# A change to a kernel

A Trainium2 kernel in raw Bass. Each change is traced through the code before it is run; then its result is given, and at the end why.

## The inputs

From the reference program:

~~~python
D_MODEL = 1024
BATCH = 1
SEQ = 1024
DEPTH = 1
BRANCH_WIDTH = D_MODEL // 2
HEAD_DIM = 64
N_BRANCH = 4
CONV_WIDTH_A = BRANCH_WIDTH
CONV_K = 3
NSA_HEADS = BRANCH_WIDTH // HEAD_DIM
NSA_KV_GROUPS = 2
NSA_REP = NSA_HEADS // NSA_KV_GROUPS
NSA_WIDTH = NSA_HEADS * HEAD_DIM
KV_WIDTH = NSA_KV_GROUPS * HEAD_DIM
CMP_BLOCK = 32
CMP_STRIDE = 16
SLC_BLOCK = 64
SLC_TOPN = 16
WIN = 512
Q_BLOCK = 128
NEG = -1e30
FORCE = 1e6
POOL_WINDOWS = (2, 4, 8, 16)
POOL_GROUPS = len(POOL_WINDOWS)
POOL_GROUP_DIM = BRANCH_WIDTH // POOL_GROUPS
POOL_WIDTH = BRANCH_WIDTH
SGU_CHUNK = 128
SGU_GROUPS = 4
SGU_WIDTH = BRANCH_WIDTH
SGU_GROUP_DIM = SGU_WIDTH // SGU_GROUPS
D_FF = 2816
FF_CONV_K = 3
RMS_EPS = 1e-6
IN_SPLITS = (CONV_WIDTH_A, CONV_WIDTH_A, CONV_WIDTH_A, NSA_WIDTH, 6 * KV_WIDTH, 3 * NSA_HEADS,
             POOL_WIDTH, 2 * SGU_WIDTH, N_BRANCH * D_MODEL)
N_IN = sum(IN_SPLITS)
kernel_name = 'hybrid_gated_parallel_mixer'
_drawn_inputs = setup_inputs
def setup_inputs(seed: int = 0) -> dict:
    key = jax.random.key(seed)
    k = jax.random.split(key, 20)
    f32 = jnp.float32
    nrm = lambda kk, shape: jax.random.normal(kk, shape, f32)
    L = DEPTH
    return {
        'x': nrm(k[0], (BATCH, SEQ, D_MODEL)),
        'norm1_g': 1.0 + 0.1 * nrm(k[1], (L, D_MODEL)),
        'w_in': nrm(k[2], (L, D_MODEL, N_IN)) * D_MODEL ** -0.5,
        'conv_a_w': nrm(k[3], (L, CONV_K, CONV_WIDTH_A)) * CONV_K ** -0.5,
        'qk_norm_g': 1.0 + 0.1 * nrm(k[4], (L, 4, HEAD_DIM)),
        'cmp_pe': 0.5 * nrm(k[5], (L, 2, CMP_BLOCK, HEAD_DIM)),
        'cmp_w1': nrm(k[6], (L, 2, CMP_BLOCK * HEAD_DIM, HEAD_DIM)) * (CMP_BLOCK * HEAD_DIM) ** -0.5,
        'cmp_w2': nrm(k[7], (L, 2, HEAD_DIM, HEAD_DIM)) * HEAD_DIM ** -0.5,
        'pool_w': nrm(k[8], (L, POOL_GROUPS, POOL_GROUP_DIM, POOL_GROUP_DIM)) * POOL_GROUP_DIM ** -0.5,
        'pool_scale': 1.0 + 0.1 * nrm(k[9], (L, POOL_WIDTH)),
        'sgu_norm_g': 1.0 + 0.1 * nrm(k[10], (L, SGU_WIDTH)),
        'sgu_w': nrm(k[11], (L, SGU_GROUPS, SGU_CHUNK, SGU_CHUNK)) * SGU_CHUNK ** -0.5,
        'sgu_b': 1.0 + 0.1 * nrm(k[12], (L, SGU_GROUPS, SGU_CHUNK)),
        'w_branch': nrm(k[13], (L, N_BRANCH, BRANCH_WIDTH, D_MODEL)) * BRANCH_WIDTH ** -0.5,
        'w_o': nrm(k[14], (L, D_MODEL, D_MODEL)) * D_MODEL ** -0.5,
        'norm2_g': 1.0 + 0.1 * nrm(k[15], (L, D_MODEL)),
        'w_up': nrm(k[16], (L, D_MODEL, 2 * D_FF)) * D_MODEL ** -0.5,
        'conv_ff_w': nrm(k[17], (L, FF_CONV_K, D_FF)) * FF_CONV_K ** -0.5,
        'w_down': nrm(k[18], (L, D_FF, D_MODEL)) * D_FF ** -0.5,
    }
def setup_inputs(seed=0):
    import zlib
    import numpy as np
    out = dict(_drawn_inputs(seed))
    spreads = {}
    factors = {'qk_norm_g': 8.0, 'sgu_norm_g': 2.76}
    for name, (base, spread) in spreads.items():
        noise = np.random.default_rng([zlib.crc32(name.encode()), seed]).standard_normal(out[name].shape)
        drawn = base * np.exp(spread * noise) if base else spread * noise
        out[name] = __import__('jax').numpy.asarray(drawn.astype(out[name].dtype))
    for name, factor in factors.items():
        out[name] = (out[name] * factor).astype(out[name].dtype)
    return out
~~~

## The kernel

This version passes the check below. Parts that the changes do not touch are left out, as marked.

~~~python
from contextlib import ExitStack
import numpy as np
import concourse.bass as bass
from concourse import mybir
ALU = mybir.AluOpType
ACT = mybir.ActivationFunctionType
F32 = mybir.dt.float32
F32R = mybir.dt.float32r
BF16 = mybir.dt.bfloat16
AX = mybir.AxisListType.X
P = 128
S = 1024
DM = 1024
BW = 512
HD = 64
GROUPS = 2
REP = 4
# ... lines 18 to 22 left out
EPS = 1e-6
NEG = -1e30
POOL_WINDOWS = (2, 4, 8, 16)
TT = S // P
KT = DM // P
BK = BW // P
# ... lines 29 to 37 left out
COL_GATE = COL_KV + 6 * KV
COL_POOL = COL_GATE + 3 * GROUPS * REP
COL_SGU = COL_POOL + BW
# ... lines 41 to 55 left out
class Chain:
    def __init__(self, eng, sem):
        self.eng, self.sem, self.n, self.base, self.at = eng, sem, 0, 0, 0
# ... lines 59 to 64 left out
        ins.then_inc(self.sem, 1)
        self.n += 1
    def wait(self):
        self.eng.wait_ge(self.sem, self.base + self.n)
# ... lines 69 to 75 stand in the diff
def after(eng, semaphore, base, n):
    if n > 0:
        eng.wait_ge(semaphore, base + n)
# ... lines 79 to 117 left out
        for n, last in enumerate(last_unit):
# ... lines 119 to 129 left out
def build(nc, x, norm1_g, w_in, conv_a_w, qk_norm_g, cmp_pe, cmp_w1, cmp_w2, pool_w, pool_scale,
# ... lines 131 to 141 left out
    with ExitStack() as ctx:
        def place(name, at_kb, shape, dt):
            return nc.alloc_sbuf_tensor_at(name, shape, dt, offset=SBUF_BASE + int(at_kb * KB))
        def sem(name):
            return ctx.enter_context(nc.semaphore(name))
        actT_h = place("actT_h", 0, [P, KT, S], F32R)
        actT_l = place("actT_l", 32, [P, KT, S], F32R)
        outb_h = place("outb_h", 64, [P, BK, S], F32R)
        outb_l = place("outb_l", 80, [P, BK, S], F32R)
        x_in = place("x_in", 64, [P, TT, DM], F32)
        w1 = place("w1", 72, [P, 2, L16, HD], F32)
        kcT = place("kcT", 88, [P, 2, S], F32)
        raw = place("raw", 96, [P, 2, 1024], F32)
# ... lines 155 to 163 left out
        qT = place("qT", 146, [P, REP, S], F32R)
        kAB = place("kAB", 162, [P, 4, S], F32R)
# ... lines 166 to 169 left out
        junk = place("junk", 162, [P, DM], F32)
# ... lines 171 to 176 left out
        ck2 = place("ck2", 187.25, [CW, HD], F32)
        ckd = place("ckd", 187.5, [CW, 2, 2, HD], F32)
        ring_h = place("ring_h", 104, [P, 2, 1024], F32R)
# ... lines 180 to 199 stand in the diff
        sgu_sq = place("sgu_sq", 200, [P, BW], F32)
        sgu_g = place("sgu_g", 160, [P, BW], F32)
        sgu_bias = place("sgu_bias", 162, [P, BK, P], F32)
# ... lines 203 to 205 left out
        sgu_u = place("sgu_u", 168, [P, BK, S], F32)
        sgu_vh = place("sgu_vh", 152, [P, 2, BW], F32R)
        sgu_vl = place("sgu_vl", 156, [P, 2, BW], F32R)
# ... lines 209 to 218 left out
        ffc = place("ffc", 88, [P, 2, S], F32)
# ... lines 220 to 239 left out
        ssq = small("ssq", [P, TT])
# ... lines 241 to 251 left out
        va = place("va", 202.25, [P, 4, TT], F32)
# ... lines 253 to 258 left out
        bank = ctx.enter_context(nc.psum_tensor("bank", [P, 8, HALF], F32))
        flat = bank[:, :, :].rearrange("p b n -> p (b n)")
        x_loaded = [sem(f"x_loaded{t}") for t in range(TT)]
# ... lines 262 to 267 left out
        sq_done = sem("sq_done")
# ... lines 269 to 317 left out
        mm_done = sem("mm_done")
        freed = sem("freed")
        sig_done = sem("sig_done")
        acc_done = sem("acc_done")
        convc_done = sem("convc_done")
        obh_done = sem("obh_done")
        obl_done = sem("obl_done")
        poolw_loaded = sem("poolw_loaded")
# ... lines 326 to 328 left out
        poolp_done = sem("poolp_done")
# ... lines 330 to 333 left out
        v_mm = sem("v_mm")
        gelu_done = sem("gelu_done")
        sguc_loaded = sem("sguc_loaded")
        sguw_masked = sem("sguw_masked")
        va_done = sem("va_done")
        vr_done = sem("vr_done")
# ... lines 340 to 344 left out
        vsl_done = sem("vsl_done")
        mix_mm = sem("mix_mm")
        mix_done = sem("mix_done")
# ... lines 348 to 354 stand in the diff
        ffc_done = sem("ffc_done")
        silu_done = sem("silu_done")
        ffh_done = sem("ffh_done")
# ... lines 358 to 366 left out
        w_in_k = w_in[0].rearrange("(k p) n -> p k n", p=P)
# ... lines 368 to 384 left out
        def _(sp):
            sp.dma_start(x_in[:, 0, :], x[0, 0:P, :]).then_inc(x_loaded[0], 16)
            sp.dma_start(norm1_b[:, :], norm1_g[0].partition_broadcast(P)).then_inc(norm_loaded, 16)
            for at, src, n in ((C_CA, conv_a_w[0].rearrange("j c -> (j c)"), 3 * BK),
                               (C_CF, conv_ff_w[0].rearrange("j c -> (j c)"), 3 * FT), (C_PS, pool_scale[0], BK)):
                sp.dma_start(chan_rows[at:at + n, :], src.rearrange("(k p) -> k p", p=P)).then_inc(const_loaded, 16)
# ... lines 391 to 393 left out
            for t in range(1, TT):
                sp.dma_start(x_in[:, t, :], x[0, t * P:(t + 1) * P, :]).then_inc(x_loaded[t], 16)
            sp.dma_start(gains[:, :, :].rearrange("p a d -> p (a d)"),
                         qk_norm_g[0].rearrange("a d -> (a d)").partition_broadcast(P)).then_inc(const2_loaded, 16)
            sp.dma_start(w2[:, :, :], cmp_w2[0].rearrange("j d e -> d j e")).then_inc(const2_loaded, 16)
            for g in range(GROUPS):
                if g:
                    sp.wait_ge(wpl_done, g * (SPLITS - len(POOL_SPLITS)))
                    sp.wait_ge(wpl_pool, g * len(POOL_SPLITS))
                for c in SPLIT_ORDER:
                    if c < 2:
                        sp.dma_start(raw_piece(c), w_in_k[:, 4 * c:4 * c + 4, COL_Q + g * QW:COL_Q + (g + 1) * QW]).then_inc(wp_loaded[c], 16)
                    elif c < 6:
                        if g and c == 2:
                            sp.wait_ge(qkT_done, g * TT)
# ... lines 409 to 413 left out
                    else:
                        sp.dma_start(graw[:, :, :], w_in_k[:, :, COL_GATE + g * GW:COL_GATE + (g + 1) * GW]).then_inc(wp_loaded[c], 16)
                if g == 0:
                    sp.wait_ge(xn_done, 4)
# ... lines 418 to 422 left out
            sp.wait_ge(wpl_done, GROUPS * (SPLITS - len(POOL_SPLITS)))
            def load(m, slot, dst, src):
                sp.wait_ge(pl_done, m + 1)
                sp.sem_inc(passed, 1)
                sp.dma_start(dst, src).then_inc(piece_loaded[slot], 16)
            def ring_piece(slot, k=KT):
                return raw[:, slot, 0:k * P].rearrange("p (k n) -> p k n", k=k)
            def load_merge(b, turn, m0):
# ... lines 431 to 433 left out
                for a in range(2):
                    load(turn * 4 + (m0 + 2 * a), 0, ring_piece(0), w_in_k[:, :, bass.ds(g0[a], P)])
                    load(turn * 4 + (m0 + 2 * a + 1), 1, ring_piece(1, BK), wb[:, :, bass.ds(y0[a], P)])
            def sp_value(v):
                return v if isinstance(v, int) else sp.snap(v)
            with sp.Fori(0, KT // 2) as t:
                load_merge(1, t, PIECE["merge1"])
            for c in range(3 * BK):
                col = (BW, 2 * BW, 0)[c % 3] + (c // 3) * P
# ... lines 443 to 454 stand in the diff
                load(PIECE["u"] + c, c % 2, ring_piece(c % 2), w_in_k[:, :, COL_SGU + c * P:COL_SGU + (c + 1) * P])
            with sp.Fori(0, KT // 2) as t:
                load_merge(3, t, PIECE["merge3"])
            for c in range(KT):
                load(PIECE["wo"] + c, c % 2, raw[:, c % 2, :], w_o[0, c * P:(c + 1) * P, :])
            sp.wait_ge(mgl_done, 1)
# ... lines 461 to 468 stand in the diff
                for c in range(4):
                    load(t * 4 + (PIECE["ff"] + c), c % 2, ring_piece(c % 2),
                         w_up[0].rearrange("(k p) n -> p k n", p=P)[:, :, bass.ds(cols[c], P)])
                for a in range(2):
                    sp.wait_ge(wdl_done, t * 2 + (a + 1))
                    sp.dma_start(wd_raw[:, a, :], w_down[0].rearrange("r n -> (r n)")[bass.ds(rows[a], P * DM)].rearrange("(p n) -> p n", p=P)).then_inc(wd_loaded[a], 16)
            for t in range(TT):
                sp.wait_ge(d_done, 2 + (FT // 2 - 1) * TT + t + 1)
                sp.dma_start(out[0, t * P:(t + 1) * P, :], x2[:, t, :]).then_inc(out_done, 16)
            sp.wait_ge(out_done, 16 * TT)
        @block.gpsimd
        def _(pool):
# ... lines 481 to 500 left out
            with pool.Fori(0, GROUPS) as g:
                for m, c in enumerate(POOL_SPLITS):
                    pool.wait_ge(wp_loaded[c], g * (16 * SPLIT_DMAS[c]) + 16 * SPLIT_DMAS[c])
                    pool.sem_inc(passed, 1)
# ... lines 505 to 509 left out
                for slot in slots:
# ... lines 511 to 520 left out
                    if slot["sum"] is not None:
                        i = slot["sum"]
                        pool.wait_ge(gated, g * NT + 3 * i + 3)
                        o = [o_gated[:, (3 * i + b) % 4, :] for b in range(3)]
                        nc.gpsimd.tensor_tensor(o[0], o[0], o[1], ALU.add).then_inc(pool_chain, 1)
# ... lines 526 to 535 stand in the diff
            pool.dma_start(sgu_w32[:, :, :], sgu_w[0].rearrange("g t s -> t g s")).then_inc(sguc_loaded, 16)
            pool.wait_ge(sguc_loaded, 48)
            nc.gpsimd.affine_select(out=sgu_w32[:, :, :], in_=sgu_w32[:, :, :], compare_op=ALU.is_ge, fill=0.0,
# ... lines 539 to 549 stand in the diff
                    act.wait_ge(xT_done, t)
                    nc.scalar.activation(actT_h[:, :, (t - 1) * P:t * P], turned_tile(0, t - 1), ACT.Copy).then_inc(xh_done, 1)
            with act.Fori(0, GROUPS) as g:
                for c in SPLIT_ORDER:
# ... lines 554 to 565 left out
                for t in range(TT + 1):
# ... lines 567 to 574 left out
                    if t < TT:
                        act.wait_ge(qa_done, g * TT + t + 1)
                        nc.scalar.activation(qr[:, :], qa[:, :], ACT.Sqrt).then_inc(qr_done, 1)
# ... lines 578 to 629 left out
            def high(m, slot, dst, src):
                act.wait_ge(piece_loaded[slot], (m // 2) * 16 + 16 if isinstance(m, int) else m)
                nc.scalar.activation(dst, src, ACT.Copy).then_inc(ph_done, 1)
            def high_ring(turn, per, m, c, slot):
# ... lines 634 to 645 stand in the diff
            high_ring(0, 4, 0, 0, 0)
            with act.Fori(0, KT // 2) as t:
                merge(1, t, PIECE["merge1"], CHUNK["merge1"], 0)
            for c in range(3 * BK):
                m, ck_ = PIECE["conv"] + c, CHUNK["conv"] + c
                high_ring(0, 4, m + 1, ck_ + 1, (c + 1) % 2)
                q = c // 3
                if c % 3 == 0:
                    act.wait_ge(mm_done, 2 + ck_ + 1)
                    if q >= 2:
                        act.wait_ge(freed, 4 + ck_ - 6 + 2)
                    nc.scalar.activation(conv_c[:, q % 2, :], flat[:, (ck_ % 4) * 1024:(ck_ % 4 + 1) * 1024], ACT.Copy).then_inc(convc_done, 1)
# ... lines 658 to 665 stand in the diff
                act.wait_ge(pooly_mm, q + 1)
                nc.scalar.activation(outb_h[:, q, :], flat[:, (2 + q % 2) * 1024:(3 + q % 2) * 1024], ACT.Copy,
# ... lines 668 to 680 stand in the diff
                act.wait_ge(poold_done, q + 1)
# ... lines 682 to 698 stand in the diff
                high_ring(0, 4, m + 1, ck_ + 1, (q + 1) % 2)
                act.wait_ge(mm_done, 2 + ck_ + 1)
                nc.scalar.activation(sgu_u[:, q, :], flat[:, (ck_ % 4) * 1024:(ck_ % 4 + 1) * 1024], ACT.Gelu).then_inc(u_done, 1)
            act.wait_ge(swT_done, 1)
            nc.scalar.activation(sgu_wh[:, :, :], bank[:, 4, :].rearrange("p (g t) -> p g t", g=BK), ACT.Copy).then_inc(swh_done, 1)
            act.wait_ge(acc_done, 2 + 3 * KT)
            act.wait_ge(vn_done, TT)
            for t in range(TT + 1):
                if t < TT:
                    if t >= 2:
                        act.wait_ge(mix_mm, t - 1)
                    nc.scalar.activation(sgu_vh[:, t % 2, :], sgu_v[:, t, :], ACT.Copy).then_inc(vsh_done, 1)
# ... lines 711 to 714 left out
            with act.Fori(0, KT // 2 - 1) as t:
                merge(3, t, PIECE["merge3"], CHUNK["merge3"], 3 * KT)
            merge(3, KT // 2 - 1, PIECE["merge3"], CHUNK["merge3"], 3 * KT, last=True)
            act.wait_ge(mm_done, 2 + CHUNK["ff"])
            for k in range(KT):
                act.wait_ge(acc_done, 2 + 3 * KT + k + 1)
                nc.scalar.activation(actT_h[:, k, :], merged[:, k, :], ACT.Copy).then_inc(mgh_done, 1)
                high(PIECE["wo"] + k, k % 2, wo_h[:, k, :], raw[:, k % 2, :])
            high_ring(0, 4, PIECE["ff"], CHUNK["ff"], 0)
            def sum_of_squares(t):
                act.wait_ge(x2_done, t + 1)
                if t:
                    act.wait_ge(sq_done, TT + t)
                nc.scalar.activation(junk2[:, :], x2[:, t, :], ACT.Square, accum_out=ssq[:, t:t + 1]).then_inc(sq_done, 1)
            def root(t0, t1, count):
                act.wait_ge(xa_done, TT + count)
                nc.scalar.activation(x2a[:, 1, t0:t1], x2a[:, 0, t0:t1], ACT.Sqrt).then_inc(xr_done, 1)
# ... lines 732 to 734 left out
            for t in range(TT):
# ... lines 736 to 739 left out
                nc.scalar.activation(actT_h[:, :, t * P:(t + 1) * P], turned_tile(4, t), ACT.Copy).then_inc(xh_done, 1)
            def ff(turn, last=False):
                m0, c0 = PIECE["ff"], CHUNK["ff"]
                for a in range(2):
                    high_ring(turn, 4, m0 + 2 * a + 1, c0 + 2 * a + 1, 1)
                    act.wait_ge(mm_done, turn * 4 + (2 + c0 + 2 * a + 1))
# ... lines 746 to 756 left out
                    act.wait_ge(freed, turn * 4 + (4 + c0 + 2 * a + 2))
# ... lines 758 to 763 left out
        def _(dve):
            ch = Chain(dve, dve_chain)
            def inverse_root(a, root, y, t, n, root_done, count):
                dve.wait_ge(root_done, count)
                ch.link(nc.vector.reciprocal(y, root))
                ch.link(nc.vector.tensor_tensor(t, y, y, ALU.mult))
                ch.link(nc.vector.tensor_tensor(t, t, a, ALU.mult))
                ch.link(nc.vector.tensor_scalar(t, t, -0.5, 1.5, ALU.mult, ALU.add))
                ch.link(nc.vector.tensor_tensor(y, y, t, ALU.mult))
            dve.sem_inc(freed, 4)
            dve.sem_inc(pl_done, 2)
            dve.sem_inc(wdl_done, 2)
            dve.sem_inc(acc_done, 2)
            dve.sem_inc(d_done, 2)
# ... lines 778 to 781 left out
            for t in range(TT + 2):
                xs = xa[:, t % 2, :]
                if t < TT:
                    dve.wait_ge(sq_done, t + 1)
                    nc.vector.tensor_scalar(xs[:, 0:1], ssq[:, t:t + 1], 1.0 / DM, EPS, ALU.mult, ALU.add).then_inc(xa_done, 1)
# ... lines 787 to 808 left out
            with dve.Fori(0, GROUPS) as g:
# ... lines 810 to 814 left out
                for t in range(TT + 1):
                    if t < TT:
# ... lines 817 to 827 left out
                        nc.vector.tensor_scalar(qa[:, :], qt[:, :], 1.0 / HD, EPS, ALU.mult, ALU.add).then_inc(qa_done, 1)
# ... lines 829 to 852 left out
                def compressed(step):
                    if step == 1:
# ... lines 855 to 861 left out
                        nc.vector.tensor_scalar(qa[0:NCMP, 0:1], qt[0:NCMP, 0:1], 1.0 / HD, EPS, ALU.mult, ALU.add).then_inc(c_dve, 1)
# ... lines 863 to 875 left out
                last = None
                for slot in slots:
                    for at, n, r0, heads, c, w in slot["pieces"]:
                        dve.wait_ge(rows_done, g * PIECES + at + 1)
                        after(dve, shift_done, g * NT, n - MAXIMA + 1)
                        nc.vector.tensor_reduce(nmx[:, n % MAXIMA, c // HALF, r0:r0 + heads],
                                                bank[:, at % 2, 0:heads * w].rearrange("p (r n) -> p r n", r=heads),
                                                AX, ALU.max, negate=True).then_inc(max_done, 1)
# ... lines 884 to 889 left out
                    last = slot["unit"]
# ... lines 891 to 913 left out
                ch.leave(GROUPS)
            def low(turn, per, m, dst, src, hi):
                dve.wait_ge(ph_done, turn * per + (m + 1))
# ... lines 917 to 927 stand in the diff
                        o = sig[:, a, h * HALF:(h + 1) * HALF]
                        nc.vector.tensor_tensor(o, o, bank[:, 2 * (2 * a + 1) + h, :], ALU.mult).then_inc(freed, 1)
                    dve.wait_ge(freed, turn * 4 + (4 + c0 + 2 * a + 2))
                    dst = merged[:, bass.ds(turn * 2 + a, 1), :].rearrange("p a n -> p (a n)")
                    if b == 1:
                        nc.vector.tensor_copy(dst, sig[:, a, :]).then_inc(acc_done, 1)
                    else:
                        nc.vector.tensor_tensor(dst, dst, sig[:, a, :], ALU.add).then_inc(acc_done, 1)
            def own(semaphore, value):
                dve.wait_ge(semaphore, value)
            low_ring(0, 0, 0)
            with dve.Fori(0, KT // 2) as t:
                merge(1, t, PIECE["merge1"], CHUNK["merge1"], 0)
            ch.link(nc.vector.memset(conv_u[:, :, 0:2], 0.0))
            for c in range(3 * BK):
                m, ck_ = PIECE["conv"] + c, CHUNK["conv"] + c
                q = c // 3
                low_ring(0, m + 1, (c + 1) % 2)
                ps = flat[:, (ck_ % 4) * 1024:(ck_ % 4 + 1) * 1024]
                u_, o_ = conv_u[:, q % 2, :], conv_o[:, q % 2, :]
                if c % 3 == 1:
                    dve.wait_ge(convc_done, q + 1)
                    dve.wait_ge(mm_done, 2 + ck_ + 1)
                    for h in range(2):
                        nc.vector.tensor_tensor(u_[:, 2 + h * HALF:2 + (h + 1) * HALF], conv_c[:, q % 2, h * HALF:(h + 1) * HALF],
                                                ps[:, h * HALF:(h + 1) * HALF], ALU.mult).then_inc(freed, 1)
                    own(freed, 4 + ck_ + 1)
                    taps = [chan[:, C_CA + j * BK + q:C_CA + j * BK + q + 1] for j in range(3)]
                    if q >= 2:
                        dve.wait_ge(obl_done, q - 1)
                    ch.link(nc.vector.tensor_scalar(o_, u_[:, 0:S], taps[0], None, ALU.mult))
                    ch.link(nc.vector.scalar_tensor_tensor(o_, u_[:, 1:S + 1], taps[1], o_, ALU.mult, ALU.add))
                    ch.link(nc.vector.scalar_tensor_tensor(o_, u_[:, 2:S + 2], taps[2], o_, ALU.mult, ALU.add))
                if c % 3 == 2:
                    dve.wait_ge(mm_done, 2 + ck_ + 1)
# ... lines 963 to 972 stand in the diff
                ch.link(nc.vector.tensor_scalar(pool_inv[:, q, :], pool_t16[:, :], float(w), None, ALU.min))
            ch.link(nc.vector.reciprocal(pool_inv[:, :, :], pool_inv[:, :, :]))
            ch.link(nc.vector.memset(pool_p[:, :, 0:16], 0.0))
            ch.link(nc.vector.memset(pool_s[:, :, 0:16], 0.0))
            def pool_low(q):
                dve.wait_ge(obh_done, BK + q + 1)
                nc.vector.scalar_tensor_tensor(outb_l[:, q, :], flat[:, (2 + q % 2) * 1024:(3 + q % 2) * 1024],
# ... lines 980 to 994 stand in the diff
                    ch.link(nc.vector.tensor_tensor(nxt[:, 16:], cur_[:, 16:], cur_[:, 16 - shift:S + 16 - shift], ALU.add))
                    cur_, shift, k = nxt, shift * 2, k + 1
                p_ = pool_p[:, q % 2, 16:]
                if q >= 1:
                    dve.wait_ge(pooldl_done, q)
                ch.link(nc.vector.scalar_tensor_tensor(pool_d[:, :], cur_[:, 16:], 1.0 / w, p_, ALU.mult, ALU.subtract))
                ch.link(nc.vector.tensor_tensor(pool_t16[:, :], cur_[:, 16:32], pool_inv[:, q, :], ALU.mult))
# ... lines 1002 to 1025 stand in the diff
                dve.sem_inc(freed, 1)
            dve.wait_ge(swh_done, 1)
            nc.vector.tensor_tensor(sgu_wl[:, :, :], bank[:, 4, :].rearrange("p (g t) -> p g t", g=BK),
                                    sgu_wh[:, :, :].bitcast(F32), ALU.subtract).then_inc(swl_done, 1)
            own(vn_done, TT)
            for t in range(TT + 1):
                if t < TT:
                    dve.wait_ge(vsh_done, t + 1)
                    nc.vector.tensor_tensor(sgu_vl[:, t % 2, :], sgu_v[:, t, :], sgu_vh[:, t % 2, :].bitcast(F32),
                                            ALU.subtract).then_inc(vsl_done, 1)
                if t >= 1:
                    k, o = t - 1, sgu_m[(t - 1) % 2][:, :, :]
                    dve.wait_ge(mix_mm, k + 1)
                    if k >= 2:
                        own(obl_done, 2 * BK + k - 1)
                    ch.link(nc.vector.tensor_tensor(o, bank[:, 6 + k % 2, :].rearrange("p (g t) -> p g t", g=BK),
                                                    sgu_bias[:, :, :], ALU.add))
                    nc.vector.tensor_tensor(o, o, sgu_u[:, :, k * P:(k + 1) * P], ALU.mult).then_inc(mix_done, 1)
                    dve.wait_ge(obh_done, 2 * BK + k + 1)
                    nc.vector.tensor_tensor(outb_l[:, :, k * P:(k + 1) * P], o, outb_h[:, :, k * P:(k + 1) * P].bitcast(F32),
                                            ALU.subtract).then_inc(obl_done, 1)
            with dve.Fori(0, KT // 2 - 1) as t:
                merge(3, t, PIECE["merge3"], CHUNK["merge3"], 3 * KT)
            merge(3, KT // 2 - 1, PIECE["merge3"], CHUNK["merge3"], 3 * KT, last=True)
            own(acc_done, 2 + 4 * KT)
            for k in range(KT):
                dve.wait_ge(mgh_done, k + 1)
                nc.vector.tensor_tensor(actT_l[:, k, :], merged[:, k, :], actT_h[:, k, :].bitcast(F32), ALU.subtract).then_inc(mgl_done, 1)
                low(0, 4, PIECE["wo"] + k, wo_l[:, k, :], raw[:, k % 2, :], wo_h[:, k, :])
            low_ring(0, PIECE["ff"], 0)
            def normed(t):
                if t >= 2:
                    dve.wait_ge(xT_done, TT + t - 1)
# ... lines 1059 to 1065 stand in the diff
            def second_norm(t0, t1, count):
                dve.wait_ge(sq_done, TT + t1)
                nc.vector.tensor_scalar(x2a[:, 0, t0:t1], ssq[:, t0:t1], 1.0 / DM, EPS, ALU.mult, ALU.add).then_inc(xa_done, 1)
                inverse_root(x2a[:, 0, t0:t1], x2a[:, 1, t0:t1], x2a[:, 2, t0:t1], x2a[:, 3, t0:t1], t1 - t0, xr_done, TT + count)
# ... lines 1070 to 1075 left out
            for t in range(TT):
# ... lines 1077 to 1083 left out
                nc.vector.tensor_tensor(actT_l[:, :, cols], turned_tile(4, t), actT_h[:, :, cols].bitcast(F32),
                                        ALU.subtract).then_inc(xl_done, 1)
            ch.link(nc.vector.memset(ffg[:, :, 0:2], 0.0))
            def add_down(turn):
                for t in range(TT):
                    dve.wait_ge(d_mm, (turn - 1) * TT + (t + 1))
                    nc.vector.tensor_tensor(x2[:, t, :], x2[:, t, :], flat[:, (2 + t % 2) * 1024:(3 + t % 2) * 1024],
                                            ALU.add).then_inc(d_done, 1)
            def ff(turn, last=False):
                m0, c0 = PIECE["ff"], CHUNK["ff"]
                for a in range(2):
                    low_ring(turn, m0 + 2 * a + 1, 1)
                    dve.wait_ge(gcopy_done, turn * 2 + (a + 1))
                    dve.sem_inc(freed, 1)
# ... lines 1098 to 1103 left out
                    nc.vector.scalar_tensor_tensor(o_, g_[:, 2:S + 2], taps[2], o_, ALU.mult, ALU.add).then_inc(ffc_done, 1)
# ... lines 1105 to 1114 left out
                    dve.wait_ge(mm_done, turn * 4 + (2 + c0 + 2 * a + 2))
                    nc.vector.tensor_tensor(o_, o_, flat[:, 1024:2048], ALU.mult).then_inc(freed, 1)
# ... lines 1117 to 1127 left out
        def _(pe):
# ... lines 1129 to 1142 left out
            with pe.Fori(0, GROUPS) as g:
# ... lines 1144 to 1151 left out
                for t in range(TT):
# ... lines 1153 to 1155 left out
                    for k in range(KT):
# ... lines 1157 to 1161 left out
                        first, last = k == 0, k == KT - 1
# ... lines 1163 to 1178 left out
                def compressed(step, part=None):
# ... lines 1180 to 1187 left out
                    elif step == 1:
                        pe.wait_ge(c_act, g * 3 + 1)
                        pe.wait_ge(const2_loaded, 32)
                        pe.sem_inc(passed, 1)
# ... lines 1192 to 1194 left out
                    else:
                        pe.wait_ge(c_dve, g * 3 + 3)
                        pe.sem_inc(passed, 1)
# ... lines 1198 to 1220 left out
                def scores(u, n, j):
# ... lines 1222 to 1226 left out
                    if kind == "cmp":
                        pe.sem_inc(passed, 1)
# ... lines 1229 to 1241 left out
                def values(u, n, j):
# ... lines 1243 to 1246 left out
                    pe.sem_inc(passed, 1)
# ... lines 1248 to 1259 left out
                for slot in slots:
# ... lines 1261 to 1272 left out
                    if slot["turn"] is not None:
# ... lines 1274 to 1276 left out
                        pe.sem_inc(passed, 1)
# ... lines 1278 to 1301 left out
                return ins
            def chunk(turn, m, c, slot, k_tiles, ah, al, tile, normed_tiles=False):
                pe.wait_ge(pl_done, turn * 4 + (2 + m + 1))
# ... lines 1305 to 1313 stand in the diff
            pe.sem_inc(mm_done, 2)
            with pe.Fori(0, KT // 2) as t:
                merge(t, PIECE["merge1"], CHUNK["merge1"], 0)
            for c in range(3 * BK):
                chunk(0, PIECE["conv"] + c, CHUNK["conv"] + c, c % 2, KT, actT_h, actT_l, (CHUNK["conv"] + c) % 4)
            with pe.Fori(0, KT // 2) as t:
                merge(t, PIECE["merge0"], CHUNK["merge0"], BK)
            def pool_product(q):
# ... lines 1322 to 1328 stand in the diff
                    cols = slice(h * HALF, (h + 1) * HALF)
                    o = bank[:, 2 * (2 + q % 2) + h, :]
                    nc.tensor.matmul(o, pool_wh[:, q, :], pool_dh[:, cols], start=True, stop=False)
# ... lines 1332 to 1357 stand in the diff
            pe.wait_ge(sguw_masked, 1)
            pe.wait_ge(freed, 4 + CHUNK["merge3"])
            for g4 in range(BK):
# ... lines 1361 to 1374 left out
            with pe.Fori(0, KT // 2) as t:
                merge(t, PIECE["merge3"], CHUNK["merge3"], 2 * BK + TT)
# ... lines 1377 to 1384 left out
            for k in range(KT):
                pe.wait_ge(mgl_done, k + 1)
                pe.wait_ge(pl_done, 2 + PIECE["wo"] + k + 1)
                if k == 0:
                    pe.wait_ge(freed, 4 + CHUNK["ff"])
# ... lines 1390 to 1418 left out
            def ff(turn):
                m0, c0 = PIECE["ff"], CHUNK["ff"]
                for c in range(4):
                    if not (isinstance(turn, int) and turn == 0 and c < 2):
                        pe.wait_ge(freed, turn * 4 + (4 + c0 + c - 1))
# ... lines 1424 to 1448 left out
~~~

## The check

Each version is built for the chip and then run in the instruction-level simulator with its race detector on. The run must end, and the outputs must be finite and agree with the reference within bounds. A version can fail by a data race, a semaphore race, a deadlock, NaN or inf, wrong values, a read of memory that it has not written, or a refusal by the build. The simulator fills memory that was never written with NaN and refuses most reads of bytes that still belong to an earlier tile.

## Change 1, to the kernel above

~~~diff
--- before.py
+++ after.py
@@ -69,7 +69,7 @@
     def link(self, ins):
         self.mark(ins)
         self.wait()
-STAGES = (("merge1", 16, 16), ("conv", 12, 12), ("merge0", 16, 16), ("pool", 4, 4), ("v", 4, 0), ("merge2", 16, 16),
+STAGES = (("merge1", 16, 16), ("conv", 12, 12), ("merge0", 16, 16), ("v", 4, 0), ("pool", 4, 4), ("merge2", 16, 16),
           ("u", 4, 4), ("merge3", 16, 16), ("wo", 8, 0), ("ff", 2 * FT, 2 * FT))
 PIECE = {name: sum(n for _, n, _ in STAGES[:i]) for i, (name, _, _) in enumerate(STAGES)}
 CHUNK = {name: sum(n for _, _, n in STAGES[:i]) for i, (name, _, _) in enumerate(STAGES)}
@@ -180,20 +180,21 @@
         ring_l = place("ring_l", 112, [P, 2, 1024], F32R)
         merged = place("merged", 120, [P, KT, S], F32)
         x2 = place("x2", 120, [P, TT, DM], F32)
-        sig = place("sig", 152, [P, 2, S], F32)
+        sig_all = place("sig_all", 152, [P, 2, S], F32)
         conv_c = place("conv_c", 160, [P, 2, S], F32)
         conv_u = place("conv_u", 168, [P, 2, S + 2], F32)
         conv_o = place("conv_o", 176.25, [P, 2, S], F32)
-        pool_p = place("pool_p", 160, [P, 2, S + 16], F32)
-        pool_s = place("pool_s", 168.25, [P, 2, S + 16], F32)
-        pool_d = place("pool_d", 176.5, [P, S], F32)
-        pool_dh = place("pool_dh", 180.5, [P, S], F32R)
-        pool_dl = place("pool_dl", 184.5, [P, S], F32R)
-        pool_w32 = place("pool_w32", 188.5, [P, BK, P], F32)
-        pool_wh = place("pool_wh", 190.5, [P, BK, P], F32R)
-        pool_wl = place("pool_wl", 192.5, [P, BK, P], F32R)
-        pool_inv = place("pool_inv", 194.5, [P, BK, 16], F32)
-        pool_t16 = place("pool_t16", 194.75, [P, 16], F32)
+        sig_0 = place("sig_0", 184.25, [P, 2, S], F32)
+        pool_p = place("pool_p", 152, [P, 2, S + 16], F32)
+        pool_s = place("pool_s", 160.25, [P, 2, S + 16], F32)
+        pool_d = place("pool_d", 168.5, [P, S], F32)
+        pool_w32 = place("pool_w32", 168.5, [P, BK, P], F32)
+        pool_dh = place("pool_dh", 172.5, [P, S], F32R)
+        pool_dl = place("pool_dl", 176.5, [P, S], F32R)
+        pool_wl = place("pool_wl", 180.5, [P, BK, P], F32R)
+        pool_wh = place("pool_wh", 200, [P, BK, P], F32R)
+        pool_inv = place("pool_inv", 182.5, [P, BK, 16], F32)
+        pool_t16 = place("pool_t16", 182.75, [P, 16], F32)
         wv_h = place("wv_h", 152, [P, KT, BW], F32R)
         wv_l = place("wv_l", 168, [P, KT, BW], F32R)
         sgu_v = place("sgu_v", 184, [P, TT, BW], F32)
@@ -348,7 +349,6 @@
         u_done = sem("u_done")
         mgh_done = sem("mgh_done")
         mgl_done = sem("mgl_done")
-        x2_loaded = sem("x2_loaded")
         wo_mm = sem("wo_mm")
         x2_done = sem("x2_done")
         gcopy_done = sem("gcopy_done")
@@ -443,12 +443,14 @@
                 load(PIECE["conv"] + c, c % 2, ring_piece(c % 2), w_in_k[:, :, col:col + P])
             with sp.Fori(0, KT // 2) as t:
                 load_merge(0, t, PIECE["merge0"])
-            sp.dma_start(pool_w32[:, :, :], pool_w[0].rearrange("g c d -> c g d")).then_inc(poolw_loaded, 16)
-            for c in range(BK):
-                load(PIECE["pool"] + c, c % 2, ring_piece(c % 2), w_in_k[:, :, COL_POOL + c * P:COL_POOL + (c + 1) * P])
             for c in range(4):
                 load(PIECE["v"] + c, c % 2, raw[:, c % 2, :].rearrange("p (k n) -> p k n", k=2),
                      w_in_k[:, 2 * c:2 * c + 2, COL_SGU + BW:COL_SGU + 2 * BW])
+            for c in range(BK):
+                if c == 1:
+                    sp.wait_ge(v_mm, TT)
+                    sp.dma_start(pool_w32[:, :, :], pool_w[0].rearrange("g c d -> c g d")).then_inc(poolw_loaded, 16)
+                load(PIECE["pool"] + c, c % 2, ring_piece(c % 2), w_in_k[:, :, COL_POOL + c * P:COL_POOL + (c + 1) * P])
             with sp.Fori(0, KT // 2) as t:
                 load_merge(2, t, PIECE["merge2"])
             for c in range(BK):
@@ -461,8 +463,7 @@
             sp.dma_start(norm2_b[:, :], norm2_g[0].partition_broadcast(P)).then_inc(norm_loaded, 16)
             for t in range(TT):
                 sp.wait_ge(mgl_done, t + 1)
-                sp.dma_start(x2[:, t, :], x[0, t * P:(t + 1) * P, :]).then_inc(x2_loaded, 16)
-                sp.wait_ge(x2_loaded, 16 * (t + 1))
+                sp.dma_start(x2[:, t, :], x[0, t * P:(t + 1) * P, :]).then_inc(x_loaded[t], 16)
             with sp.Fori(0, FT // 2) as t:
                 cols = [sp.snap((t * 2 + a) * P + up * D_FF) for a in range(2) for up in range(2)]
                 rows = [sp.snap(t * (2 * P * DM) + a * P * DM) for a in range(2)]
@@ -526,10 +527,10 @@
                         pool.wait_ge(pool_chain, g * TT + i + 1)
                         nc.gpsimd.tensor_tensor(o[0], o[0], o[2], ALU.add).then_inc(summed, 1)
                 pool.wait_ge(ol_done, g * TT + TT)
-            pool.wait_ge(mm_done, 2 + CHUNK["pool"])
+            pool.wait_ge(v_mm, TT)
             nc.gpsimd.iota(pool_t16[:, :], pattern=[[1, 16]], base=1, channel_multiplier=0,
                            allow_small_or_imprecise_dtypes=True).then_inc(iota_done, 1)
-            pool.wait_ge(v_mm, TT)
+            pool.wait_ge(obl_done, 2 * BK)
             pool.dma_start(sgu_g[:, :], sgu_norm_g[0].partition_broadcast(P)).then_inc(sguc_loaded, 16)
             pool.dma_start(sgu_bias[:, :, :].rearrange("p g t -> p (g t)"),
                            sgu_b[0].rearrange("g t -> (g t)").partition_broadcast(P)).then_inc(sguc_loaded, 16)
@@ -539,11 +540,16 @@
                                     base=0, pattern=[[0, BK], [-1, P]], channel_multiplier=1).then_inc(sguw_masked, 1)
         @block.scalar
         def _(act):
+            def input_squares(t):
+                act.wait_ge(x_loaded[t], 16)
+                if t:
+                    act.wait_ge(sq_done, t)
+                nc.scalar.activation(junk[:, :], x_in[:, t, :], ACT.Square, accum_out=ssq[:, t:t + 1]).then_inc(sq_done, 1)
+            input_squares(0)
             for t in range(TT + 1):
+                if t + 1 < TT:
+                    input_squares(t + 1)
                 if t < TT:
-                    act.wait_ge(x_loaded[t], 16)
-                    nc.scalar.activation(junk[:, :], x_in[:, t, :], ACT.Square,
-                                         accum_out=ssq[:, t:t + 1]).then_inc(sq_done, 1)
                     act.wait_ge(xa_done, t + 1)
                     nc.scalar.activation(xa[:, t % 2, 1:2], xa[:, t % 2, 0:1], ACT.Sqrt).then_inc(xr_done, 1)
                 if t >= 1:
@@ -634,12 +640,16 @@
                 act.wait_ge(piece_loaded[slot], turn * (per // 2 * 16) + (m // 2 * 16 + 16))
                 act.wait_ge(mm_done, turn * per + (c + 1))
                 nc.scalar.activation(ring_h[:, slot, :], raw[:, slot, :], ACT.Copy).then_inc(ph_done, 1)
-            def merge(b, turn, m0, c0, t0, last=False):
+            def merge(b, turn, m0, c0, t0, last=False, beside=None, beside_at=0):
+                sig = sig_0 if b == 0 else sig_all
                 for a in range(2):
                     for p in (2 * a, 2 * a + 1):
                         if not (last and p == 3):
-                            high_ring(turn, 4, m0 + p + 1, c0 + p + 1, (p + 1) % 2)
+                            nxt = m0 + p + 1 + (4 if b == 0 and beside and p == 3 else 0)
+                            high_ring(turn, 4, nxt, c0 + p + 1, (p + 1) % 2)
                         if p == 2 * a:
+                            if beside and a == beside_at:
+                                beside()
                             act.wait_ge(mm_done, turn * 4 + (2 + c0 + p + 1))
                             act.wait_ge(acc_done, turn * 2 + (t0 + a + 1))
                             nc.scalar.activation(sig[:, a, :], flat[:, p * 1024:(p + 1) * 1024], ACT.Sigmoid).then_inc(sig_done, 1)
@@ -658,8 +668,18 @@
                 if c % 3 == 2:
                     act.wait_ge(freed, 4 + ck_ + 1)
                     nc.scalar.activation(outb_h[:, q, :], conv_o[:, q % 2, :], ACT.Copy).then_inc(obh_done, 1)
-            with act.Fori(0, KT // 2) as t:
+            def value_weights():
+                for c in range(4):
+                    high(PIECE["v"] + c, c % 2, wv_h[:, 2 * c:2 * c + 2, :], raw[:, c % 2, :].rearrange("p (k n) -> p k n", k=2))
+            with act.Fori(0, KT // 2 - 1) as t:
                 merge(0, t, PIECE["merge0"], CHUNK["merge0"], KT)
+            merge(0, KT // 2 - 1, PIECE["merge0"], CHUNK["merge0"], KT, beside=value_weights, beside_at=1)
+            act.wait_ge(acc_done, 2 + 2 * KT)
+            for t in range(TT):
+                act.wait_ge(v_mm, t + 1)
+                nc.scalar.activation(sgu_v[:, t, :], bank[:, t, :], ACT.Gelu).then_inc(gelu_done, 1)
+            act.wait_ge(va_done, 1)
+            nc.scalar.activation(va[:, 1, :], va[:, 0, :], ACT.Sqrt).then_inc(vr_done, 1)
             act.wait_ge(poolw_loaded, 16)
             nc.scalar.activation(pool_wh[:, :, :], pool_w32[:, :, :], ACT.Copy).then_inc(poolw_h, 1)
             def pool_out(q):
@@ -668,13 +688,10 @@
                                      scale=chan[:, C_PS + q:C_PS + q + 1]).then_inc(obh_done, 1)
             for q in range(BK):
                 m, ck_ = PIECE["pool"] + q, CHUNK["pool"] + q
-                if q < BK - 1:
-                    high_ring(0, 4, m + 1, ck_ + 1, (q + 1) % 2)
+                high_ring(0, 4, m + 1, ck_ + 1, (q + 1) % 2)
                 act.wait_ge(mm_done, 2 + ck_ + 1)
                 if q >= 2:
                     act.wait_ge(poold_done, q - 1)
-                if q == 0:
-                    act.wait_ge(acc_done, 2 + 2 * KT)
                 nc.scalar.activation(pool_p[:, q % 2, 16:], flat[:, (q % 2) * 1024:(q % 2 + 1) * 1024], ACT.Copy).then_inc(poolp_done, 1)
                 if q >= 1:
                     pool_out(q - 1)
@@ -682,17 +699,8 @@
                 if q >= 1:
                     act.wait_ge(pooly_mm, q)
                 nc.scalar.activation(pool_dh[:, :], pool_d[:, :], ACT.Copy).then_inc(pooldh_done, 1)
-            pool_out(BK - 1)
-            act.wait_ge(obl_done, 2 * BK)
-            for c in range(4):
-                high(PIECE["v"] + c, c % 2, wv_h[:, 2 * c:2 * c + 2, :], raw[:, c % 2, :].rearrange("p (k n) -> p k n", k=2))
-            high_ring(0, 4, PIECE["merge2"], CHUNK["merge2"], 0)
-            for t in range(TT):
-                act.wait_ge(v_mm, t + 1)
-                nc.scalar.activation(sgu_v[:, t, :], bank[:, t, :], ACT.Gelu).then_inc(gelu_done, 1)
-            act.wait_ge(va_done, 1)
-            nc.scalar.activation(va[:, 1, :], va[:, 0, :], ACT.Sqrt).then_inc(vr_done, 1)
-            with act.Fori(0, KT // 2) as t:
+            merge(2, 0, PIECE["merge2"], CHUNK["merge2"], 2 * KT, beside=lambda: pool_out(BK - 1))
+            with act.Fori(1, KT // 2) as t:
                 merge(2, t, PIECE["merge2"], CHUNK["merge2"], 2 * KT)
             for q in range(BK):
                 m, ck_ = PIECE["u"] + q, CHUNK["u"] + q
@@ -917,11 +925,14 @@
                 nc.vector.tensor_tensor(dst, src, hi.bitcast(F32), ALU.subtract).then_inc(pl_done, 1)
             def low_ring(turn, m, slot):
                 low(turn, 4, m, ring_l[:, slot, :], raw[:, slot, :], ring_h[:, slot, :])
-            def merge(b, turn, m0, c0, t0, last=False):
+            def merge(b, turn, m0, c0, t0, last=False, beside=None, beside_at=0):
+                sig = sig_0 if b == 0 else sig_all
                 for a in range(2):
                     low_ring(turn, m0 + 2 * a + 1, 1)
+                    if beside and a == beside_at:
+                        beside()
                     if not (last and a == 1):
-                        low_ring(turn, m0 + 2 * a + 2, 0)
+                        low_ring(turn, m0 + 2 * a + 2 + (4 if b == 0 and beside and a == 1 else 0), 0)
                     dve.wait_ge(sig_done, turn * 2 + (t0 + a + 1))
                     dve.wait_ge(mm_done, turn * 4 + (2 + c0 + 2 * a + 2))
                     for h in range(2):
@@ -963,10 +974,20 @@
                     nc.vector.tensor_tensor(o_, o_, ps, ALU.mult).then_inc(freed, 1)
                     dve.wait_ge(obh_done, q + 1)
                     nc.vector.tensor_tensor(outb_l[:, q, :], o_, outb_h[:, q, :].bitcast(F32), ALU.subtract).then_inc(obl_done, 1)
-            with dve.Fori(0, KT // 2) as t:
+            def value_weights():
+                for c in range(4):
+                    low(0, 4, PIECE["v"] + c, wv_l[:, 2 * c:2 * c + 2, :], raw[:, c % 2, :].rearrange("p (k n) -> p k n", k=2),
+                        wv_h[:, 2 * c:2 * c + 2, :])
+            with dve.Fori(0, KT // 2 - 1) as t:
                 merge(0, t, PIECE["merge0"], CHUNK["merge0"], KT)
+            merge(0, KT // 2 - 1, PIECE["merge0"], CHUNK["merge0"], KT, beside=value_weights, beside_at=1)
+            for t in range(TT):
+                dve.wait_ge(gelu_done, t + 1)
+                ch.link(nc.vector.tensor_tensor(sgu_sq[:, :], sgu_v[:, t, :], sgu_v[:, t, :], ALU.mult))
+                ch.link(nc.vector.tensor_reduce(va[:, 3, t:t + 1], sgu_sq[:, :], AX, ALU.add))
+            nc.vector.tensor_scalar(va[:, 0, :], va[:, 3, :], 1.0 / BW, EPS, ALU.mult, ALU.add).then_inc(va_done, 1)
+            inverse_root(va[:, 0, :], va[:, 1, :], va[:, 2, :], va[:, 3, :], TT, vr_done, 1)
             dve.wait_ge(poolw_h, 1)
-            own(obl_done, BK)
             nc.vector.tensor_tensor(pool_wl[:, :, :], pool_w32[:, :, :], pool_wh[:, :, :].bitcast(F32), ALU.subtract).then_inc(poolw_l, 1)
             dve.wait_ge(iota_done, 1)
             for q, w in enumerate(POOL_WINDOWS):
@@ -980,15 +1001,11 @@
                                                chan[:, C_PS + q:C_PS + q + 1], outb_h[:, q, :].bitcast(F32),
                                                ALU.mult, ALU.subtract).then_inc(obl_done, 1)
             for q, w in enumerate(POOL_WINDOWS):
-                if q < BK - 1:
-                    low_ring(0, PIECE["pool"] + q + 1, (q + 1) % 2)
+                low_ring(0, PIECE["pool"] + q + 1, (q + 1) % 2)
+                dve.wait_ge(poolp_done, q + 1)
+                dve.sem_inc(freed, 1)
                 if q >= 1:
                     pool_low(q - 1)
-                dve.wait_ge(poolp_done, q + 1)
-                if q == 0:
-                    dve.sem_inc(freed, 1)
-                else:
-                    dve.sem_inc(freed, 1)
                 cur_, shift, k = pool_p[:, q % 2, :], 1, 0
                 while shift < w:
                     nxt = pool_s[:, k % 2, :]
@@ -1002,24 +1019,13 @@
                 nc.vector.tensor_tensor(pool_d[:, 0:16], pool_t16[:, :], p_[:, 0:16], ALU.subtract).then_inc(poold_done, 1)
                 dve.wait_ge(pooldh_done, q + 1)
                 nc.vector.tensor_tensor(pool_dl[:, :], pool_d[:, :], pool_dh[:, :].bitcast(F32), ALU.subtract).then_inc(pooldl_done, 1)
-            pool_low(BK - 1)
-            own(obl_done, 2 * BK)
-            for c in range(4):
-                low(0, 4, PIECE["v"] + c, wv_l[:, 2 * c:2 * c + 2, :], raw[:, c % 2, :].rearrange("p (k n) -> p k n", k=2),
-                    wv_h[:, 2 * c:2 * c + 2, :])
-            low_ring(0, PIECE["merge2"], 0)
-            for t in range(TT):
-                dve.wait_ge(gelu_done, t + 1)
-                ch.link(nc.vector.tensor_tensor(sgu_sq[:, :], sgu_v[:, t, :], sgu_v[:, t, :], ALU.mult))
-                ch.link(nc.vector.tensor_reduce(va[:, 3, t:t + 1], sgu_sq[:, :], AX, ALU.add))
-            nc.vector.tensor_scalar(va[:, 0, :], va[:, 3, :], 1.0 / BW, EPS, ALU.mult, ALU.add).then_inc(va_done, 1)
-            inverse_root(va[:, 0, :], va[:, 1, :], va[:, 2, :], va[:, 3, :], TT, vr_done, 1)
+            merge(2, 0, PIECE["merge2"], CHUNK["merge2"], 2 * KT, beside=lambda: pool_low(BK - 1))
+            with dve.Fori(1, KT // 2) as t:
+                merge(2, t, PIECE["merge2"], CHUNK["merge2"], 2 * KT)
             dve.wait_ge(sguc_loaded, 48)
             for t in range(TT):
                 nc.vector.scalar_tensor_tensor(sgu_v[:, t, :], sgu_v[:, t, :], va[:, 2, t:t + 1], sgu_g[:, :],
                                                ALU.mult, ALU.mult).then_inc(vn_done, 1)
-            with dve.Fori(0, KT // 2) as t:
-                merge(2, t, PIECE["merge2"], CHUNK["merge2"], 2 * KT)
             for q in range(BK):
                 low_ring(0, PIECE["u"] + q + 1, (q + 1) % 2)
                 dve.wait_ge(u_done, q + 1)
@@ -1059,7 +1065,7 @@
                 nc.vector.scalar_tensor_tensor(xn2[:, t % 2, :], x2[:, t, :], x2a[:, 2, t:t + 1], norm2_b[:, :],
                                                ALU.mult, ALU.mult).then_inc(xn_done, 1)
             def residual(t):
-                dve.wait_ge(x2_loaded, 16 * (t + 1))
+                dve.wait_ge(x_loaded[t], 32)
                 dve.wait_ge(wo_mm, t + 1)
                 b = 2 * (t % 4) if t < 4 else 2 * (t % 2)
                 nc.vector.tensor_tensor(x2[:, t, :], x2[:, t, :], flat[:, b * HALF:(b + 2) * HALF], ALU.add).then_inc(x2_done, 1)
@@ -1305,9 +1311,11 @@
                 pe.wait_ge(freed, turn * 4 + (c + 1))
                 product(k_tiles, lambda k: ring_h[:, slot, k * P:(k + 1) * P], lambda k: ring_l[:, slot, k * P:(k + 1) * P],
                         ah, al, 2 * tile, normed_tiles).then_inc(mm_done, 1)
-            def merge(turn, m0, c0, branch_ready):
+            def merge(turn, m0, c0, branch_ready, beside=None):
                 for a in range(2):
                     chunk(turn, m0 + 2 * a, c0 + 2 * a, 0, KT, actT_h, actT_l, 2 * a)
+                    if beside and a == 0:
+                        beside()
                     if branch_ready:
                         pe.wait_ge(obl_done, branch_ready)
                     chunk(turn, m0 + 2 * a + 1, c0 + 2 * a + 1, 1, BK, outb_h, outb_l, 2 * a + 1)
@@ -1322,7 +1330,7 @@
                 pe.wait_ge(poolw_l, 1)
                 pe.wait_ge(pooldl_done, q + 1)
                 if q < 2:
-                    pe.wait_ge(freed, 4 + CHUNK["pool"] - 2 + q + 1)
+                    pe.wait_ge(gelu_done, TT)
                 else:
                     pe.wait_ge(obl_done, BK + q - 1)
                 for h in range(2):
@@ -1332,26 +1340,26 @@
                     nc.tensor.matmul(o, pool_wh[:, q, :], pool_dl[:, cols], start=False, stop=False)
                     ins = nc.tensor.matmul(o, pool_wl[:, q, :], pool_dh[:, cols], start=False, stop=True)
                 ins.then_inc(pooly_mm, 1)
-            for q in range(BK):
-                ready = CHUNK["pool"] + q - (4 if q < 2 else 2)
-                pe.wait_ge(freed, 4 + ready + 1)
-                chunk(0, PIECE["pool"] + q, CHUNK["pool"] + q, q % 2, KT, actT_h, actT_l, q % 2)
-                if q >= 1:
-                    pool_product(q - 1)
-            pool_product(BK - 1)
             pe.wait_ge(pl_done, 2 + PIECE["v"] + 4)
-            pe.wait_ge(freed, 4 + CHUNK["merge2"])
             for t in range(TT):
-                if t >= 4:
-                    pe.wait_ge(obl_done, 2 * BK)
+                pe.wait_ge(freed, 4 + CHUNK["pool"] - (2 if t < 4 else 0))
                 for k in range(KT):
                     xh, xl = (a[:, k, t * P:(t + 1) * P] for a in (actT_h, actT_l))
                     nc.tensor.matmul(bank[:, t, :], xh, wv_h[:, k, :], start=k == 0, stop=False)
                     nc.tensor.matmul(bank[:, t, :], xh, wv_l[:, k, :], start=False, stop=False)
                     ins = nc.tensor.matmul(bank[:, t, :], xl, wv_h[:, k, :], start=False, stop=k == KT - 1)
                 ins.then_inc(v_mm, 1)
-            pe.wait_ge(gelu_done, TT)
-            with pe.Fori(0, KT // 2) as t:
+            for q in range(BK):
+                if q < 2:
+                    pe.wait_ge(gelu_done, 2 * (q + 1))
+                else:
+                    pe.wait_ge(freed, 4 + CHUNK["pool"] + q - 1)
+                chunk(0, PIECE["pool"] + q, CHUNK["pool"] + q, q % 2, KT, actT_h, actT_l, q % 2)
+                if q >= 1:
+                    pool_product(q - 1)
+            pe.wait_ge(freed, 4 + CHUNK["merge2"])
+            merge(0, PIECE["merge2"], CHUNK["merge2"], 2 * BK, beside=lambda: pool_product(BK - 1))
+            with pe.Fori(1, KT // 2) as t:
                 merge(t, PIECE["merge2"], CHUNK["merge2"], 2 * BK)
             for q in range(BK):
                 chunk(0, PIECE["u"] + q, CHUNK["u"] + q, q % 2, KT, actT_h, actT_l, q)
~~~

### Trace

1. Hunks in order.
   - STAGES puts "v" before "pool", so PIECE moves; CHUNK is unchanged because v has 0 chunks.
   - Placement: `sig` becomes `sig_all` (152) and `sig_0` (184.25); the pool buffers move to 152..184 and `pool_wh` to 200.
   - `x2_loaded` goes; `x_loaded[t]` is reused at 32.
   - SP loads v pieces first, and `pool_w32` after `v_mm` reaches TT.
   - GpSimd: iota waits on `v_mm`, the sgu constants on `obl_done` 2*BK.
   - ACT: squares run one tile ahead; merge gains `beside`; value weights sit inside the last merge0 trip; Gelu and Sqrt precede pool.
   - DVE mirrors this, and the sgu_v scaling moves after merge2.
   - PE: v matmuls, then pool chunks, with the last pool product inside merge2 trip 0.

2. Piece numbers. merge1 starts at 0, conv 16, merge0 28, v 44, pool 48, merge2 52, u 68, as before from merge2 on. CHUNK: merge1 0, conv 16, merge0 28, pool 44, merge2 48, u 64. In the pool stage the piece index is 4 ahead of the old chunk pairing. The last merge0 trip on ACT (turn 3, m0=28): p=0,1,2 prefetch 29,30,31 (+12 = 41,42,43). At p=3, nxt = 28+4+4 = 36, +12 = 48, which is pool piece 0, with c = c0+4 = 32 (+12 = 44). Slot 0 and 48 even agree.

3. Order of ph_done on ACT in that trip: a=0 gives 41, 42; a=1, p=2: high_ring 43, then `beside()` with pieces 44..47, then sigmoid, then p=3 high_ring 48. So the order is 43,44,45,46,47,48, the same as the pieces. DVE: a=1: low_ring(m0+3=43), beside 44..47, low_ring(28+4+4 → 48). The pl_done counts line up, and SP's `sp.wait_ge(pl_done, m + 1)` means raw slots free two pieces back.

4. Does ACT stall in the trip? Piece 43 and 44..47 need SP loads, which need pl_done, i.e. DVE lows, which need ph_done. DVE before reaching a=1 finishes the a=0 multiply, which needs sig 0 and mm. ACT's a=0 sigmoid precedes. ACT high_ring 43 needs mm_done ≥ 12+c0+3 (=43), chunks through 42 minus the initial 2, so chunk 40 done; no loop. High 48 waits mm_done ≥ 44, i.e. chunks 0..41 done. PE chunk 41 needs pl_done ≥ 2+41+1. Available.
   Then the freed condition: PE chunk 42 waits freed ≥ 43, fine. Sigmoid a=1 needs mm ≥ 12+2+28+3 = 45, so chunk 42 done, whose piece 42 low was issued by DVE in a=0. Closed.

5. wv_h at 152..168 and wv_l at 168..184 written during the last merge0 trip. `sig_all` and `conv_*` lie there. merge0 uses sig_0 (184.25..192.25), disjoint. conv_o is 176.25..184.25, so sig_0 starts exactly at its end. conv_o readers: the final `outb_l` subtract, DVE, then obl_done; wv_l is written by DVE, and its own earlier merge0 work lies between. In-order DVE without a wait suffices only if completion is observed: PE waits obl_done ≥ KT... passes branch_ready BK, so chunk 29 follows obl_done BK, and DVE waits mm_done on it. ACT writes of wv_h over conv_c/conv_u: DVE readers are ordered by the same chain. Closed.

6. sgu_v is 184..200, over sig_0. ACT Gelu waits `acc_done, 2 + 2*KT`; acc_done counts merge1's 8 plus merge0's 8 = 18 with the initial 2. All merge0 reads of sig are then done. Bank 0..7: PE v tiles t<4 write banks 0..3 after freed ≥ 4+44-2 = 46. freed after merge0's a=0 last trip: 4+42 = 46. Banks 0-3 are chunks 40, 41, freed by it; t≥4 waits 48. freed counts only by DVE in order, so exact.

7. pool buffers after v. pool_p 152..160.125, pool_s 160.25..168.375, pool_d 168.5, dh 172.5, dl 176.5, wl 180.5..182.5, inv 182.5, t16 182.75. All overlay wv_h/wv_l, read by PE until v_mm TT. iota waits v_mm TT; pool_w32 DMA waits it; ACT pool_p follows gelu waits of v_mm 8; DVE follows gelu_done 8, itself after v_mm. sgu_v ends at 200; pool_t16 ends 182.8125. Closed.
   pool_w32 (168.5..170.5) shares pool_d: the reads are poolw_h (ACT) and pool_wl (DVE), then DVE writes pool_d much later. Does DVE order its own read of pool_w32 by pool_wl's write? It increments poolw_l with no own wait, but `ch.link` steps wait only dve_chain. dve_chain is a later increment on DVE; strict FIFO completes in order, with links between, so a link wait on a later op implies the earlier one. The Trainium skill states VectorE's queue is strict FIFO.

8. pool_wh at 200..202 versus `sgu_sq` at 200, [P, 512] F32 = 2 KiB, 200..202. sgu_sq is written and read by DVE in the va loop. ACT writes pool_wh after `act.wait_ge(va_done, 1)`, and the last reduce is linked before va_done. sgu_sq is used only there. Closed. `va` at 202.25 is clear.

9. SP: `if c == 1: wait v_mm TT` then pool_w32, then piece 49. v_mm needs pieces 44..47, all loaded. Pool piece 48 loads before. SP stalling delays nothing earlier. PE v order: pl_done ≥ 2+44+4 = 50, i.e. 48 lows. ACT poolw_loaded wait comes after gelu; DVE low_ring 49 comes after; PE chunk pool 0 needs low 48, already done by DVE in merge0. Closed.

10. Pool phase on PE: q=0 waits gelu_done 2 (banks 0,1), q=1 waits 4 (banks 2,3), and chunk waits freed ≥ c+1 = 45, 46. q=2: freed ≥ 4+44+1 = 49, q=3: 50; DVE increments one per q, after poolp_done. pool_product q<2 waits gelu_done 8 (banks 4..7), q≥2 waits obl_done BK+q-1 = 5 for q=2, which is pool_low(0). DVE q=1 does pool_low(0), needing obh ACT pool_out(0) after pool_p(1) copy, needing mm for chunk 45: PE issues chunk 45 before pool_product(0). pool_out(0) needs pooly_mm 1. Fine.
   PE q=2: chunk 46 needs freed 49 (poolp 1) and low_ring 50, which is DVE q=1. Good. DVE q=1 low_ring(50) waits ph 50, ACT q=1 high_ring 50 with mm_done ≥ c+1 = 46. Chunks 0..43 done. Good.

11. ACT q=3: high_ring(52, c=48) slot 0: mm_done ≥ 49, 47 chunks (0..46). Then pool_p(3), pool_out(2), poold wait q+1=4, pooldh. DVE q=3: low 52, pool_p, pool_low(2), compute, pooldl. PE: chunk 47, pool_product(2), then freed ≥ 52: four pool increments make 48+4 = 52. merge2 chunk 48 on tile 0 (banks 0,1): freed ≥ 49 and poolp 2 read is freed 51. Good. Then pool_product(3) into banks 6,7: obl_done ≥ 6 (pool_low(1)), satisfied. Chunk 49 waits obl_done 8, writes tile 1 (banks 2,3): freed 52. pool_low(3) on DVE needs obh 8 from ACT.

12. ACT merge(2,0): p=0: high_ring 53, mm_done ≥ c0+1+1 = 50, chunk 47 done; then pool_out(3), pooly_mm 4. Then sigmoid writes sig_all (152..160) over pool_p! Last readers of pool_p: the two DVE q=3 ops that write `pool_d`. Order: ACT's earlier wait poold_done 4 covers the last read. sig_all a=1 at 156..160 likewise. DVE pool_s at 160.25 up is untouched. Chunk 50, tile 2 (banks 4,5): pooly q=2 was evacuated by pool_low(2); PE waits obl_done 8 before chunk 49. Chunk 51 banks 6,7 follows. Good. Does `sig` in merge2's trips select sig_all with b=2? Yes, and merge1, merge3 too.

13. DVE merge(2,0): low_ring 53, pool_low(3), then low_ring 54. ACT high 54 needs mm_done ≥ 51 (chunk 48), done. Sigmoid a=0 on ACT waits mm for chunk 48 only. No cycle.

14. GpSimd constants: sgu_g at 160..162, sgu_bias 162..164, sgu_w32 in left-out lines. They overlay pool_s and possibly pool_d/dh/dl. Gate `obl_done` 8 means pool_low(3), after pooly_mm 4; PE reads of dh, dl, wl done, DVE pool_s reads done. sgu_g at 160 misses sig_all's 160 end. DVE waits sguc_loaded 48 after merge2; SP, ACT and PE do not need it in between. sgu_u (168) is written by ACT Gelu after merge2; pool_dl readers are long done. sgu_vh (152..156) and sgu_vl (156..160) follow acc_done 2+24 and vn_done 8, so sig_all is read out.

15. vn later: sgu_v rescaled after merge2; DVE own(vn_done). sgu_v 184..200 must survive pool and merge2: wl ends 182.5, pool_inv 182.75. va[:,2] survives, since nothing printed writes 202.25.

16. Squares: `input_squares(t+1)` waits sq_done t+1 on ACT itself: sq_done t+1 comes from tile t. Count closes. junk is shared with a self wait. xa_done sequence unchanged. xa_done for x2 unaffected.

17. x_loaded reuse: DMA #2 on x_loaded[t], +16 → 32. The earlier wait at 16 in ACT and any DVE/other readers of x_in is long past; the issue is gated by mgl_done, which follows ACT. x2 at 120 over merged[t]: gate mgl_done t+1, as before. The removed SP wait for each load only serialised the shared semaphore; now each has its own. norm_loaded is unaffected. `x_loaded[t]` at 32 cannot be met early because the first use stops at 16. SP's final out DMA waits for `d_done`, which follows residual.

18. Removed `own(obl_done, BK)` on DVE: it ordered conv_o reads against pool buffers; now wv_l writes to it are ordered by step 5, via mm_done after PE's obl_done wait. The removed ACT `obl_done 2*BK` is replaced by v using disjoint lifetimes. ACT Copy to wv_h overlays `conv_c`, read before. In the merge0 Fori, sig_0 reuse waits acc_done, as before.

19. Forecast: every moved buffer finds an ordering wait. The riskiest access is pool_wh over sgu_sq at 200, closed by `act.wait_ge(va_done, 1)`; next sig_0 under sgu_v, closed by `acc_done, 2 + 2 * KT`. What remains open is sgu_w32's left-out address. A pass is expected.

Verdict before the run: it passes the check (chance of passing: 80 in 100).

### Result

The version passed the check.

## Why change 1 passed

A near version deadlocked:

~~~text
DeadlockException: Deadlock detected!
simulate(): machine quiescent with 42 timeline(s) still parked — deadlock:
  core 0 I-2107: parked on SemWait { wait: SyncWait { sync_type: semaphore, id: 167, ant_name: Some("piece_loaded0"), wait_mode: sem_ge_imm, wait_value: Some(400), wait_reg: None }, receive_overhead_ns: 4 }
  core 0 I-357: parked on SemWait { wait: SyncWait { sync_type: semaphore, id: 187, ant_name: Some("v_mm"), wait_mode: sem_ge_imm, wait_value: Some(8), wait_reg: None }, receive_overhead_ns: 0 }
[cut]
~~~

From that version to this one:

~~~diff
--- before.py
+++ after.py
@@ -447,7 +447,8 @@
                 load(PIECE["v"] + c, c % 2, raw[:, c % 2, :].rearrange("p (k n) -> p k n", k=2),
                      w_in_k[:, 2 * c:2 * c + 2, COL_SGU + BW:COL_SGU + 2 * BW])
-            sp.wait_ge(v_mm, TT)
-            sp.dma_start(pool_w32[:, :, :], pool_w[0].rearrange("g c d -> c g d")).then_inc(poolw_loaded, 16)
             for c in range(BK):
+                if c == 1:
+                    sp.wait_ge(v_mm, TT)
+                    sp.dma_start(pool_w32[:, :, :], pool_w[0].rearrange("g c d -> c g d")).then_inc(poolw_loaded, 16)
                 load(PIECE["pool"] + c, c % 2, ring_piece(c % 2), w_in_k[:, :, COL_POOL + c * P:COL_POOL + (c + 1) * P])
             with sp.Fori(0, KT // 2) as t:
~~~

The weak place is where SP waits for the v product: piece 48, the first pool piece, is consumed before that product ends. In the last merge0 trip ACT runs `high_ring(turn, 4, nxt, ...)` with nxt = 36, so it waits for `piece_loaded[0]` at 96 + 304 = 400, which is piece 48. DVE must do the low half of piece 48 before its second pair of multiplies, which take `freed` from 46 to 48. PE issues v tiles 0 to 3 at `freed` 46, but from t = 4 it waits for `4 + CHUNK["pool"]` = 48.

In the near version SP waits for `v_mm` 8 before loading piece 48. The message shows exactly those two waits: `piece_loaded0` at 400 (likely ACT, the printed waiter) and `v_mm` at 8 (SP by the diff, though GpSimd waits for the same value before its iota and the message names no engine). By the code `v_mm` stops at 4, because DVE waits for `ph_done` 49 and PE for `freed` 48.

Here `if c == 1:` lets load(48) go first; it needs only `pl_done` 49, the lows up to piece 46. Piece 49 is converted only after the Gelus, so SP may wait there.

The rule, from the code and the message: a load that a semaphore's producers need to reach a value must be issued before its in-order queue waits for that value.

On a chip. No chip run of this version is shown, and a pass in the simulator leaves that open.

The trace in hindsight. The forecast was right. Step 9 decided it with "Pool piece 48 loads before", but did not follow `freed` 48 back through DVE's low of piece 48, the cycle the near version shows.

Step 4 is false twice. For piece 43, "12+c0+3 (=43)" should be 44, chunks up to 41. "High 48 waits mm_done ≥ 44" should be 45, chunks up to 42. PE can still reach both.

Step 10 is false in "mm_done ≥ c+1 = 46": for piece 50 it is 47, chunks up to 44.

Step 5's "obl_done ≥ KT" should be BK, 4. Its "ACT writes of wv_h over conv_c/conv_u" is false for `conv_u`: `wv_h` ends at 168, where `conv_u` begins, so `conv_u` lies under `wv_l`, which DVE writes.

Step 14 left `sgu_w32`'s place open; the pass settles that for the simulator. Step 8's "used only there" rests on printed lines alone.

To carry over. When stages are reordered and the next stage's first piece is prefetched inside the previous one, check that the loading queue issues that piece before it waits for any semaphore value that the producers cannot reach without the prefetch.
